# A change to a kernel

A Trainium2 kernel in raw Bass. Each change is traced through the code before it is run; then its result is given, and at the end why.

## The inputs

From the reference program:

~~~python
D_MODEL = 1024
BATCH = 1
SEQ = 1024
DEPTH = 1
N_MIXERS = 2
MLA_HEADS = 16
Q_LORA = 384
KV_LORA = 256
QK_NOPE = 64
QK_ROPE = 32
V_HEAD = 64
ROPE_THETA = 10000.0
Q_BLOCK = 128
MLA_IN = Q_LORA + KV_LORA + QK_ROPE
POOL_WINDOWS = (2, 4, 8, 16)
POOL_GROUPS = len(POOL_WINDOWS)
POOL_GROUP_DIM = D_MODEL // POOL_GROUPS
MOE_GROUPS = 4
EXPERTS_PER_GROUP = 8
N_EXPERTS = MOE_GROUPS * EXPERTS_PER_GROUP
MOE_TOP_K = 2
EXPERT_FF = D_MODEL // 4
DN_ALPHA = (2.0 * DEPTH) ** 0.25
DN_BETA = (8.0 * DEPTH) ** -0.25
LN_EPS = 1e-5
RMS_EPS = 1e-6
N_MLA_LAYERS = (DEPTH + N_MIXERS - 1) // N_MIXERS
N_POOL_LAYERS = DEPTH // N_MIXERS
kernel_name = 'hybrid_mla_pool_hmoe_deepnorm_adaln'
_drawn_inputs = setup_inputs
def setup_inputs(seed: int = 0) -> dict:
    key = jax.random.key(seed)
    ks = jax.random.split(key, 24)
    f32 = jnp.float32
    def nrm(k, shape, scale):
        return jax.random.normal(k, shape, f32) * scale
    offsets = jax.random.randint(ks[2], (BATCH, 1), 0, 1024, dtype=jnp.int32)
    positions = (offsets + jnp.arange(SEQ, dtype=jnp.int32)[None, :]).astype(jnp.int32)
    return {
        'x': nrm(ks[0], (BATCH, SEQ, D_MODEL), 1.0),
        'c': nrm(ks[1], (BATCH, D_MODEL), 1.0),
        'positions': positions,
        'w_mod': nrm(ks[3], (DEPTH, D_MODEL, 6 * D_MODEL), 0.5 * D_MODEL ** -0.5),
        'b_mod': nrm(ks[4], (DEPTH, 6 * D_MODEL), 0.01),
        'ln_g': 1.0 + nrm(ks[5], (DEPTH, 2, D_MODEL), 0.02),
        'ln_b': nrm(ks[6], (DEPTH, 2, D_MODEL), 0.01),
        'w_in': nrm(ks[7], (N_MLA_LAYERS, D_MODEL, MLA_IN), D_MODEL ** -0.5),
        'q_norm_g': 1.0 + nrm(ks[8], (N_MLA_LAYERS, Q_LORA), 0.02),
        'kv_norm_g': 1.0 + nrm(ks[9], (N_MLA_LAYERS, KV_LORA), 0.02),
        'w_uq': nrm(ks[10], (N_MLA_LAYERS, Q_LORA, MLA_HEADS * (QK_NOPE + QK_ROPE)), Q_LORA ** -0.5),
        'w_ukv': nrm(ks[11], (N_MLA_LAYERS, KV_LORA, MLA_HEADS * (QK_NOPE + V_HEAD)), KV_LORA ** -0.5),
        'w_o': nrm(ks[12], (N_MLA_LAYERS, MLA_HEADS * V_HEAD, D_MODEL), DN_BETA * (MLA_HEADS * V_HEAD) ** -0.5),
        'w_pool': nrm(ks[13], (N_POOL_LAYERS, POOL_GROUPS, POOL_GROUP_DIM, POOL_GROUP_DIM), DN_BETA * POOL_GROUP_DIM ** -0.5),
        'pool_scale': 1.0 + nrm(ks[14], (N_POOL_LAYERS, D_MODEL), 0.1),
        'w_group_router': nrm(ks[15], (DEPTH, D_MODEL, MOE_GROUPS), D_MODEL ** -0.5),
        'b_group_router': nrm(ks[16], (DEPTH, MOE_GROUPS), 0.01),
        'w_expert_router': nrm(ks[17], (DEPTH, D_MODEL, N_EXPERTS), D_MODEL ** -0.5),
        'b_expert_router': nrm(ks[18], (DEPTH, N_EXPERTS), 0.01),
        'w_gate': nrm(ks[19], (DEPTH, N_EXPERTS, D_MODEL, EXPERT_FF), D_MODEL ** -0.5),
        'w_up': nrm(ks[20], (DEPTH, N_EXPERTS, D_MODEL, EXPERT_FF), D_MODEL ** -0.5),
        'w_down': nrm(ks[21], (DEPTH, N_EXPERTS, EXPERT_FF, D_MODEL), DN_BETA * EXPERT_FF ** -0.5),
    }
def setup_inputs(seed=0):
    import zlib
    import numpy as np
    out = dict(_drawn_inputs(seed))
    spreads = {}
    factors = {'b_mod': 4.036,
     'ln_b': 3.02,
     'q_norm_g': 8.0,
     'kv_norm_g': 6.839,
     'b_group_router': 7.327,
     'b_expert_router': 5.462}
    for name, (base, spread) in spreads.items():
        noise = np.random.default_rng([zlib.crc32(name.encode()), seed]).standard_normal(out[name].shape)
        drawn = base * np.exp(spread * noise) if base else spread * noise
        out[name] = __import__('jax').numpy.asarray(drawn.astype(out[name].dtype))
    for name, factor in factors.items():
        out[name] = (out[name] * factor).astype(out[name].dtype)
    return out
~~~

## The kernel

This version passes the check below. Parts that the changes do not touch are left out, as marked.

~~~python
from contextlib import ExitStack
import numpy as np
import concourse.bass as bass
from concourse import mybir
F32, F32R, BF16, I32, U32 = mybir.dt.float32, mybir.dt.float32r, mybir.dt.bfloat16, mybir.dt.int32, mybir.dt.uint32
ALU = mybir.AluOpType
ACT = mybir.ActivationFunctionType
AX = mybir.AxisListType
P = 128
D = 1024
S = 1024
T = S // P
KD = D // P
H = 16
QL, KVL, NOPE, ROPE, VH = 384, 256, 64, 32, 64
HR = ROPE // 2
ZW = QL + KVL + ROPE
QH = NOPE + ROPE
KVH = NOPE + VH
# ... lines 20 to 25 left out
SCALE = float(QH) ** -0.5
# ... lines 27 to 35 left out
def build_trunk(nc, x, c, positions, w_mod, b_mod, ln_g, ln_b, w_in, q_norm_g, kv_norm_g, w_uq, w_ukv, w_o,
                w_gr, b_gr, w_er, b_er, w_gate, w_up, w_down, out):
    inv_freq = (1.0 / np.float32(10000.0) ** (np.arange(0, ROPE, 2, dtype=np.float32) / np.float32(ROPE))).astype(np.float32)
# ... lines 39 to 41 left out
    with ctx:
# ... lines 43 to 46 left out
        PS = ctx.enter_context(nc.psum_tensor("banks", [P, 8, 512], F32))
        start_of = {}
        def region(name, words):
            start_of[name] = (nc.sbuf_base + 31) // 32 * 32
            reg = sb(name, [P, words])
            assert nc.sbuf_base == start_of[name] + 4 * words
# ... lines 53 to 58 left out
        reg_up = region("reg_up", 3 * H * QH + 2 * H * KVH)
        reg_lat = region("reg_lat", 5 * D)
        reg_work = region("reg_work", 11264)
# ... lines 62 to 65 left out
        o_tok = reg_h[:].rearrange("p (t d) -> p t d", t=T)
        xa = o_tok
        acc = reg_mod[:]
        wuq_sb = reg_up[:, 0:3 * H * QH].rearrange("p (k n) -> p k n", k=3)
        wukv_sb = reg_up[:, 3 * H * QH:].rearrange("p (k n) -> p k n", k=2)
        qlatT = reg_lat[:, 0:3 * D].rearrange("p (k s) -> p k s", k=3)
        kvlatT = reg_lat[:, 3 * D:5 * D].rearrange("p (k s) -> p k s", k=2)
        g1p, A2, B2, Ga, Ba = (reg_lat[:, i * D:(i + 1) * D] for i in range(5))
        at = [0]
        def work(n):
            at[0] += n
            assert at[0] <= 11264
            return reg_work[:, at[0] - n:at[0]]
        win_sb = work(KD * ZW).rearrange("p (k n) -> p k n", k=KD)
        MOD_BUFS = 4
        mod_w = [reg_up[:, i * 2 * D:(i + 1) * 2 * D] for i in range(MOD_BUFS)]
        zs = [work(ZW) for _ in range(2)]
        sq_junk = work(QL)
        k_rope = work(T * ROPE).rearrange("p (t r) -> p t r", t=T)
        k_rot = work(T * ROPE).rearrange("p (t r) -> p t r", t=T)
        rope_k = work(4 * T * HR).rearrange("p (a t r) -> p a t r", a=4, t=T)
        at[0] = 0
        work(4 * S)
        kT_hi = [parts_at(f"kT_hi{i}", "reg_work", i * S, [P, S]) for i in range(2)]
        qT_hi = [parts_at(f"qT_hi{i}", "reg_work", (2 + i) * S, [P, S]) for i in range(2)]
        kT_lo = [parts_at(f"kT_lo{i}", "reg_klo", i * S, [P, S]) for i in range(2)]
        qT_lo = [parts_at(f"qT_lo{i}", "reg_mod", i * S, [P, S]) for i in range(2)]
        v_h = [work(T * VH).rearrange("p (t d) -> p t d", t=T) for _ in range(2)]
        k_h = work(T * NOPE).rearrange("p (t d) -> p t d", t=T)
        q_h = work(T * QH).rearrange("p (t d) -> p t d", t=T)
        rope_tmp = work(4 * T * HR).rearrange("p (a t r) -> p a t r", a=4, t=T)
        probs = [work(S) for _ in range(2)]
        pT = [work(S).rearrange("p (b q) -> p b q", b=T) for _ in range(2)]
        at[0] = 0
        work(2 * D)
        oT_hi = [parts_at(f"oT_hi{i}", "reg_work", i * D, [P, KD, P]) for i in range(2)]
        oT_lo = [parts_at(f"oT_lo{i}", "reg_mod", i * D, [P, KD, P]) for i in range(2)]
        wo_hi = parts_at("wo_hi", "reg_up", 0, [P, KD, D])
# ... lines 104 to 117 stand in the diff
        lng2, lnb2 = reg_lat[:, 0:D], reg_lat[:, D:2 * D]
        te_cmp = reg_lat[:, 2 * D:2 * D + E]
        place = reg_lat[:, 4 * D:4 * D + T * E].rearrange("p (t e) -> p t e", e=E)
        picked = reg_lat[:, 4 * D + T * E:4 * D + 3 * T * E].rearrange("p (a t e) -> p a t e", a=TOPK, e=E)
        hot = reg_x[:, 7 * D:7 * D + TOPK * T * E].rearrange("p (a t e) -> p a t e", a=TOPK, t=T)
        hot_in = reg_x[:, 0:TOPK * T * P].rearrange("p (a t j) -> p a t j", a=TOPK, t=T)
        hot_dv = reg_x[:, 2 * D:2 * D + TOPK * T * 2 * TILES_MAX].rearrange("p (a n j) -> p a n j", n=TOPK * T, a=2)
        over = reg_x[:, 7 * D + TOPK * T * E:7 * D + 3 * T * E].rearrange("p (e t) -> p e t", t=T)
        wgu = [reg_mod[:, 0:KD * 2 * FF].rearrange("p (k n) -> p k n", k=KD),
               reg_up[:, 0:KD * 2 * FF].rearrange("p (k n) -> p k n", k=KD)]
        wdn = [reg_mod[:, KD * 2 * FF:KD * 2 * FF + 2 * D].rearrange("p (k n) -> p k n", k=2),
# ... lines 129 to 131 left out
        ident = sb("ident", [P, P])
        ones = sb("ones", [P, P])
# ... lines 134 to 213 left out
        mod_done = sem("mod_done")
# ... lines 215 to 233 left out
        krT_done = sem("krT_done")
        krT_out = sem("krT_out")
        krT_lo = sem("krT_lo")
# ... lines 237 to 239 left out
        oT_rest = sem("oT_rest")
        proj_done = sem("proj_done")
        proj_out = sem("proj_out")
        q_rot = sem("q_rot")
        s_done = sem("s_done")
        max_done = sem("max_done")
        exp_done = sem("exp_done")
# ... lines 247 to 249 left out
        o_done = sem("o_done")
        o_out = sem("o_out")
        bc_done = sem("bc_done")
        bc_out = sem("bc_out")
        ld_ln = sem("ld_ln")
        ld_ln2 = sem("ld_ln2")
        ld_xs = [sem(f"ld_xs{i}") for i in range(2)]
        oT_done = sem("oT_done")
# ... lines 258 to 314 left out
        MOD_STEPS = 3 * KD
        PROJ = 8
        POOL_ADDS = 2
        @block.sync
        def _(sp):
# ... lines 320 to 323 left out
            def load_mod(n):
                if n >= MOD_BUFS:
                    sp.wait_ge(mod_done, n - MOD_BUFS + 1)
                sec, k = n // KD, n % KD
                sp.dma_start(mod_w[n % MOD_BUFS], wm[:, k, sec * 2 * D:(sec + 1) * 2 * D]).then_inc(ld_mod[n % MOD_BUFS], 16)
# ... lines 329 to 331 left out
            sp.dma_start(acc[0:1, 0:2 * D], b_mod[:, 0:2 * D]).then_inc(ld_bmod[0], 16)
# ... lines 333 to 338 left out
            sp.dma_start(acc[0:1, 2 * D:], b_mod[:, 2 * D:]).then_inc(ld_bmod[1], 16)
            with nc.allow_non_contiguous_dma(reason="three vectors of at most 1024 elements"):
                sp.dma_start(qg_col[:], q_norm_g.rearrange("o (k p) -> p (o k)", p=P)).then_inc(ld_small, 16)
                sp.dma_start(kvg_col[:], kv_norm_g.rearrange("o (k p) -> p (o k)", p=P)).then_inc(ld_small, 16)
                sp.dma_start(pos_i[:], positions.rearrange("o (t p) -> p (o t)", p=P)).then_inc(ld_small, 16)
            sp.dma_start(w_rt[:, :, 0:G], w_gr[0].rearrange("(k p) n -> p k n", p=P)).then_inc(ld_small, 16)
            sp.dma_start(w_rt[:, :, G:], w_er[0].rearrange("(k p) n -> p k n", p=P)).then_inc(ld_small, 16)
            sp.dma_start(b_rt[:, 0:G], b_gr.broadcast_to([P, G])).then_inc(ld_small, 16)
            sp.dma_start(b_rt[:, G:], b_er.broadcast_to([P, E])).then_inc(ld_small, 16)
            for n in range(KD, MOD_STEPS):
                load_mod(n)
            sp.wait_ge(mod_done, MOD_STEPS)
            sp.dma_start(wuq_sb, w_uq[0].rearrange("(k p) n -> p k n", p=P)).then_inc(ld_up, 16)
# ... lines 352 to 361 stand in the diff
                if t >= 1:
                    sp.wait_ge(h2_done, t)
                    sp.dma_start(h2_rows[(t - 1) * P:t * P, :], h2[(t - 1) % 2]).then_inc(h2_stored[(t - 1) % 2], 16)
            sp.wait_ge(h2_done, T)
            sp.dma_start(h2_rows[(T - 1) * P:, :], h2[(T - 1) % 2]).then_inc(h2_stored[(T - 1) % 2], 16)
            sp.wait_ge(tiles_known, 1)
            rounds_less = sp.value_load(rounds_i[0:1, 1:2], min_val=T - 2, max_val=TILES_MAX // 2 - 2)
            def expert(j):
                return sp.value_load(te_i[0:1, bass.ds(j, 1)], min_val=0, max_val=E - 1)
            def load_gate_up(e, b):
                for w, at0 in ((w_gate, 0), (w_up, FF)):
# ... lines 373 to 408 left out
        @block.tensor
        def _(pe):
            def mm(o, a, b, start, stop):
                return nc.tensor.matmul(o, a, b, start=start, stop=stop, skip_group_check=True)
            pe.wait_ge(consts, 1)
            def xT_group(g):
                half, k = g // KD, g % KD
                pe.wait_ge(ld_x[half], 16)
                if g >= 4:
                    pe.wait_ge(xT_out, g - 3)
                for t in range(4):
# ... lines 420 to 432 stand in the diff
            def z_tile(t):
                b = 2 * (t % 2)
                if t >= 2:
                    pe.wait_ge(z_out, t - 1)
                for lo, hi in ((0, 512), (512, ZW)):
                    for k in range(KD):
                        ins = mm(PS[:, b + lo // 512, 0:hi - lo], hT[:, k, t * P:(t + 1) * P],
                                 win_sb[:, k, lo:hi], k == 0, k == KD - 1)
                ins.then_inc(z_done, 1)
            def zn_tile(t):
# ... lines 443 to 445 left out
                for j in range(5):
                    bank, off = (4, j) if j < 3 else (5, j - 3)
                    ins = nc.tensor.transpose(PS[:, bank, off * P:(off + 1) * P], zs[t % 2][:, j * P:(j + 1) * P], ident[:])
                ins.then_inc(znT_done, 1)
            z_tile(0)
            for g in range(KD, 2 * KD):
                xT_group(g)
# ... lines 453 to 456 left out
            def mm_parts(o, a_hi, a_lo, b_hi, b_lo, start, stop):
                mm(o, a_hi, b_hi, start, False)
                mm(o, a_hi, b_lo, False, False)
                return mm(o, a_lo, b_hi, False, stop)
            def project(m, hn, hp):
                bank = proj_bank(hn, m)
                if isinstance(hn, int) and hn == 0:
                    if m < 2:
                        pe.wait_ge(znT_out, 4 + 4 * m)
                    if m == 2:
                        pe.wait_ge(z_out, T)
                    if m >= 4:
                        pe.wait_ge(proj_out, m - 1 if m < 6 else m - 3)
                else:
                    pe.wait_ge(proj_out, hn * PROJ + m)
                    if m == 0 or m > 4:
                        pe.wait_ge(lo_out, hn * 4 + max(m - 4, 0))
                half = m % 2
                if m < 2:
                    for t in range(4):
                        for k in range(3):
                            ins = mm(PS[:, bank, t * QH:(t + 1) * QH], qlatT[:, k, (half * 4 + t) * P:(half * 4 + t + 1) * P],
                                     wuq_sb[:, k, bass.ds(hn * QH, QH)], k == 0, k == 2)
                elif m < 4:
                    for t in range(4):
                        for k in range(2):
                            ins = mm(PS[:, bank, t * KVH:(t + 1) * KVH], kvlatT[:, k, (half * 4 + t) * P:(half * 4 + t + 1) * P],
                                     wukv_sb[:, k, bass.ds(hn * KVH, KVH)], k == 0, k == 1)
                elif m < 6:
                    pe.sem_inc(k_turn, 1)
                    for t in range(4):
                        ins = nc.tensor.transpose(PS[0:NOPE, bank, t * P:(t + 1) * P], k_h[:, half * 4 + t, :], ident[:])
                else:
                    if m == 6:
                        pe.wait_ge(q_rot, hn + 1)
                    for t in range(4):
                        ins = nc.tensor.transpose(PS[0:QH, bank, t * P:(t + 1) * P], q_h[:, half * 4 + t, :], ident[:])
                ins.then_inc(proj_done, 1)
            def scores(h, hp, i):
                b, w = 2 * (i % 2), (i + 1) * P
                if not (isinstance(h, int) and h == 0 and i < 2):
                    pe.wait_ge(exp_done, h * T + (i - 1))
                if i == 0:
                    pe.wait_ge(lo_out, h * 4 + 4)
                qs = slice(i * P, (i + 1) * P)
                at0, lo = score_start(i), 0
                while lo < w:
                    bank, off = b + (at0 + lo) // 512, (at0 + lo) % 512
                    hi = min(w, lo + 512 - off)
                    mm_parts(PS[:, bank, off:off + hi - lo], qT_hi[hp][0:QH, qs], qT_lo[hp][0:QH, qs],
                             kT_hi[hp][0:QH, lo:hi], kT_lo[hp][0:QH, lo:hi], True, hi < w)
                    if hi == w:
                        ins = mm(PS[:, bank, off + hi - lo - P:off + hi - lo], ident_bf[:], causal_bf[:], False, True)
                    lo = hi
                ins.then_inc(s_done, 1)
            def turn(h, i):
                pe.wait_ge(exp_done, h * T + (i + 1))
                for g in range(1 if i < 4 else 2):
                    n = group_at(i) + g
                    if not (isinstance(h, int) and h == 0 and n < 2):
                        pe.wait_ge(pT_out, h * 12 + (n - 1))
                    for k in range(4 * g, min(4 * g + 4, i + 1)):
                        ins = nc.tensor.transpose(PS[:, 4 + n % 2, (k % 4) * P:(k % 4 + 1) * P],
                                                  probs[i % 2][:, k * P:(k + 1) * P], ident[:])
                    ins.then_inc(pT_done, 1)
            def values(h, hp, i):
                pe.wait_ge(pT_out, h * 12 + (group_at(i) + (1 if i < 4 else 2)))
                if not (isinstance(h, int) and h == 0 and i == 0):
                    pe.wait_ge(o_out, h * T + i)
# ... lines 526 to 531 stand in the diff
                        project(i, h + 1, 1 - hp)
# ... lines 533 to 538 stand in the diff
                        turn(h - 1, T - 1)
                    if i >= 2:
                        values(h, hp, i - 2)
                    elif not first:
                        values(h - 1, 1 - hp, T - 2 + i)
# ... lines 544 to 585 stand in the diff
                    if t >= 2:
                        pe.wait_ge(yo_used, t - 1)
                cols = slice(half * 512, (half + 1) * 512)
                for k in range(KD):
                    ins = mm_parts(PS[:, 2 + 2 * (t % 2) + half, :], oT_hi[t % 2][:, k, :], oT_lo[t % 2][:, k, :],
                                   wo_hi[:, k, cols], wo_lo[:, k, cols], k == 0, k == KD - 1)
                if half == 1:
                    ins.then_inc(yo_done, 1)
            def turn_h2(t):
                pe.wait_ge(h2_done, t + 1)
                for half in range(2):
                    if t == 0 and half == 0:
                        pe.wait_ge(bc_out, 8)
                    elif t >= 1:
                        pe.wait_ge(lg_out if half == 0 else h2T_out, t if half == 0 else 2 * t)
                    for k in range(4):
                        ins = nc.tensor.transpose(PS[:, 6 + half, k * P:(k + 1) * P],
                                                  h2[t % 2][:, (half * 4 + k) * P:(half * 4 + k + 1) * P], ident[:])
                    ins.then_inc(h2T_done, 1)
            def route(t):
                pe.wait_ge(h2T_out, 2 * t + 2)
# ... lines 607 to 613 stand in the diff
                out_proj(t, 0)
# ... lines 615 to 624 stand in the diff
            route(T - 1)
            pe.wait_ge(member_done, 1)
            for t in range(T):
                for u in range(t + 1):
                    mm(PS[:, 0, t * E:(t + 1) * E], before_bf[:] if u == t else ones_bf[:], member[:, u, :], u == 0, u == t)
            for u in range(T):
                ins = mm(PS[:, 1, 0:E], ones_bf[:], member[:, u, :], u == 0, u == T - 1)
            ins.then_inc(rank_done, 1)
            pe.wait_ge(te_in, 1)
            mm(PS[0:1, 5, 0:P], te_col[:], ident[:], True, True).then_inc(te_turned, 1)
            for n in range(TOPK * T):
                if n % 4 == 0:
                    pe.wait_ge(hot_done, n // 4 + 1)
                ins = mm(PS[:, 2, 0:TILES_MAX], hot_in[:, n // T, n % T, :], hot_dv[:, 0, n, :], n == 0, n == TOPK * T - 1)
            ins.then_inc(idx_acc, 1)
            pe.wait_ge(hot_weighed, 1)
            for n in range(TOPK * T):
                ins = mm(PS[:, 3, 0:TILES_MAX], hot_in[:, n // T, n % T, :], hot_dv[:, 1, n, :], n == 0, n == TOPK * T - 1)
# ... lines 643 to 645 left out
            def turn_rows(i, b):
# ... lines 647 to 651 left out
                for half in range(2):
                    for k in range(4):
                        ins = nc.tensor.transpose(PS[:, half, k * P:(k + 1) * P], rows[:, half * 4 + k, :], ident[:])
                ins.then_inc(xgT_done, 1)
            def hidden(i, b):
# ... lines 657 to 659 left out
                for k in range(KD):
                    ins = mm(PS[:, 2 + b, :], xgT[b][:, k, :], wgu[b][:, k, :], k == 0, k == KD - 1)
                ins.then_inc(hid_done, 1)
            def turn_hidden(i, b):
                pe.wait_ge(he_done, i * 2 + (b + 1))
                for k in range(2):
                    ins = nc.tensor.transpose(PS[:, 4, k * P:(k + 1) * P], he[b].rearrange("p (q k) -> p k q", k=2)[:, k, :], ident[:])
                ins.then_inc(heT_done, 1)
            def down(i, b):
# ... lines 669 to 671 left out
                for half in range(2):
                    for k in range(2):
                        ins = mm(PS[:, 6 + half, :], heT[b][:, k, :], wdn[b][:, k, half * 512:(half + 1) * 512], k == 0, k == 1)
# ... lines 675 to 690 left out
        def _(act):
# ... lines 692 to 703 left out
            for t in range(T):
# ... lines 705 to 712 left out
                for j in range(5):
                    src = PS[:, 4, j * P:(j + 1) * P] if j < 3 else PS[:, 5, (j - 3) * P:(j - 2) * P]
                    dst = qlatT[:, j, t * P:(t + 1) * P] if j < 3 else kvlatT[:, j - 3, t * P:(t + 1) * P]
                    gw = qg_col[:, j:j + 1] if j < 3 else kvg_col[:, j - 3:j - 2]
                    ins = nc.scalar.activation(dst, src, ACT.Copy, scale=gw)
                ins.then_inc(znT_out, 1)
            def copy_out(m, hn, hp):
                act.wait_ge(proj_done, hn * PROJ + (m + 1))
                half, bank = m % 2, proj_bank(hn, m)
                ts = slice(half * 4, half * 4 + 4)
                if m < 2:
                    ins = nc.scalar.activation(q_h[:, ts, :], PS[:, bank, 0:4 * QH].rearrange("p (t d) -> p t d", t=4), ACT.Copy)
                elif m < 4:
                    src = PS[:, bank, :].rearrange("p (t d) -> p t d", t=4)
                    nc.scalar.activation(k_h[:, ts, :], src[:, :, 0:NOPE], ACT.Copy)
                    ins = nc.scalar.activation(v_h[hp][:, ts, :], src[:, :, NOPE:], ACT.Copy)
                elif m < 6:
                    ins = nc.scalar.activation(kT_hi[hp][0:NOPE, half * 512:(half + 1) * 512], PS[0:NOPE, bank, :], ACT.Copy)
                else:
                    ins = nc.scalar.activation(qT_hi[hp][0:QH, half * 512:(half + 1) * 512], PS[0:QH, bank, :], ACT.Copy, scale=SCALE)
                ins.then_inc(proj_out, 1)
            def softmax(h, hp, i):
# ... lines 735 to 738 left out
                at0 = score_start(i)
                nc.scalar.activation(probs[i % 2][:, 0:w], PS[:, b:b + 2, :].rearrange("p a n -> p (a n)")[:, at0:at0 + w], ACT.Exp,
                                     bias=neg_max[:, i:i + 1], accum_out=row_sum[:, hp * T + i:hp * T + i + 1]).then_inc(exp_done, 1)
            def head(h, hp, nxt):
                for i in range(T):
                    if nxt and i >= 4:
                        copy_out(i, h + 1, 1 - hp)
                    softmax(h, hp, i)
                    if nxt and i < 4:
                        copy_out(i, h + 1, 1 - hp)
                    if not nxt:
# ... lines 750 to 772 stand in the diff
                for half in range(2):
                    act.wait_ge(oT_done, 2 * t + half + 1)
                    nc.scalar.activation(oT_hi[t % 2][:, half * 4:half * 4 + 4, :],
                                         PS[:, half, :].rearrange("p (k q) -> p k q", k=4), ACT.Copy).then_inc(oT_out, 1)
            def h2T_copy(t):
                act.wait_ge(std_in, t + 1)
                nc.scalar.activation(std[:, t:t + 1], mv[:, t, 1:2], ACT.Sqrt, bias=eps_ln[:]).then_inc(std_done, 1)
                for half in range(2):
                    act.wait_ge(h2T_done, 2 * t + half + 1)
                    if half == 0 and t >= 1:
                        act.wait_ge(lg_done, t)
                    nc.scalar.activation(h2T[:, half * 4:half * 4 + 4, :],
                                         PS[:, 6 + half, :].rearrange("p (k q) -> p k q", k=4), ACT.Copy).then_inc(h2T_out, 1)
# ... lines 786 to 797 left out
            def rows_out(i, b):
                act.wait_ge(xgT_done, i * 2 + (b + 1))
                nc.scalar.activation(xgT[b][:, 0:4, :], PS[:, 0, :].rearrange("p (k q) -> p k q", k=4), ACT.Copy).then_inc(xgT_outA, 1)
# ... lines 801 to 818 left out
        def _(dve):
# ... lines 820 to 825 left out
            dve_.memset(acc[:, 0:2 * D], 0.0).then_inc(acc_zero, 1)
            dve_.memset(acc[:, 2 * D:], 0.0).then_inc(acc_zero, 1)
# ... lines 828 to 832 left out
            def mod_step(n):
                sec, k = n // KD, n % KD
                a = acc[:, sec * 2 * D:(sec + 1) * 2 * D]
                dve.wait_ge(ld_mod[n % MOD_BUFS], 16 * (n // MOD_BUFS + 1))
                if n >= 1:
                    dve.wait_ge(mod_done, n)
                dve_.scalar_tensor_tensor(out=a, in0=mod_w[n % MOD_BUFS], scalar=c_act[:, k:k + 1], in1=a,
                                          op0=ALU.mult, op1=ALU.add).then_inc(mod_done, 1)
# ... lines 841 to 856 left out
                then(dve_.scalar_tensor_tensor(out=ang[:], in0=turns[:], scalar=-part, in1=ang[:], op0=ALU.mult, op1=ALU.add))
            then(dve_.tensor_scalar(turns[:], ang[:], float(np.pi / 2), None, ALU.add))
            then(dve_.tensor_scalar(cos_t[:], turns[:], float(np.pi), -TWO_PI, ALU.is_gt, ALU.mult))
            then(dve_.tensor_tensor(turns[:], turns[:], cos_t[:], ALU.add))
            then(dve_.tensor_scalar(turns[:], turns[:], PI_F, -PI_F, ALU.min, ALU.max))
            dve_.tensor_scalar(ang[:], ang[:], PI_F, -PI_F, ALU.min, ALU.max).then_inc(ang_done, 1)
            for t in range(T):
                dve.wait_ge(z_done, t + 1)
                if t >= 2:
                    dve.wait_ge(znT_done, t - 1)
                b = 2 * (t % 2)
# ... lines 868 to 874 stand in the diff
                dve_.tensor_scalar(zs[t % 2][:, 0:QL], zs[t % 2][:, 0:QL], rrms[:, t, 0:1], None, ALU.mult)
                dve_.tensor_scalar(zs[t % 2][:, QL:QL + KVL], zs[t % 2][:, QL:QL + KVL], rrms[:, t, 1:2], None,
                                   ALU.mult).then_inc(zn_done, 1)
            def row_max(h, i):
                dve.wait_ge(s_done, h * T + (i + 1))
                b, w, at0 = 2 * (i % 2), (i + 1) * P, score_start(i)
                dve_.tensor_reduce(neg_max[:, i:i + 1], PS[:, b:b + 2, :].rearrange("p a n -> p (a n)")[:, at0:at0 + w], AX.X, ALU.max,
                                   negate=True).then_inc(max_done, 1)
            def turned(h, i):
                for g in range(1 if i < 4 else 2):
                    n = group_at(i) + g
                    dve.wait_ge(pT_done, h * 12 + (n + 1))
                    if g == 0 and not (isinstance(h, int) and h == 0 and i < 2):
                        dve.wait_ge(o_done, h * T + (i - 1))
                    k0, k1 = 4 * g, min(4 * g + 4, i + 1)
                    dve_.tensor_copy(pT[i % 2][:, k0:k1, :],
                                     PS[:, 4 + n % 2, 0:(k1 - k0) * P].rearrange("p (k q) -> p k q", k=k1 - k0)).then_inc(pT_out, 1)
            def rest(m, hn, hp):
                dve.wait_ge(proj_out, hn * PROJ + (m + 1))
                half, bank = m % 2, proj_bank(hn, m)
                cols = slice(half * 512, (half + 1) * 512)
                if m < 6:
                    ins = dve_.tensor_tensor(kT_lo[hp][0:NOPE, cols], PS[0:NOPE, bank, :], kT_hi[hp][0:NOPE, cols].bitcast(F32), ALU.subtract)
                else:
                    ins = dve_.scalar_tensor_tensor(out=qT_lo[hp][0:QH, cols], in0=PS[0:QH, bank, :], scalar=SCALE,
                                                    in1=qT_hi[hp][0:QH, cols].bitcast(F32), op0=ALU.mult, op1=ALU.subtract)
                ins.then_inc(lo_out, 1)
            def finish(h, hp, i):
                dve.wait_ge(exp_done, h * T + (i + 1))
                dve_.reciprocal(inv_sum[:, i:i + 1], row_sum[:, hp * T + i:hp * T + i + 1]).then_inc(inv_done, 1)
                dve.wait_ge(o_done, h * T + (i + 1))
# ... lines 906 to 911 stand in the diff
                        rest(7, h + 1, 1 - hp)
                    row_max(h, i)
                    if nxt and 4 <= i < 7:
                        rest(i, h + 1, 1 - hp)
                    if i >= 1:
                        turned(h, i - 1)
                    elif not first:
                        turned(h - 1, T - 1)
                    if i >= 2:
                        finish(h, hp, i - 2)
                    elif not first:
                        finish(h - 1, 1 - hp, T - 2 + i)
# ... lines 924 to 943 stand in the diff
                    dve.wait_ge(oT_out, 2 * t + half + 1)
                    if t >= 2 and half == 0:
# ... lines 946 to 968 stand in the diff
            def normalise(t, r):
                dve_.bn_stats(bn[:, 0, :], r[:, 0:512])
                then(dve_.bn_stats(bn[:, 1, :], r[:, 512:D]))
                dve_.bn_aggr(mv[:, t, :], bn[:].rearrange("p a b -> p (a b)")).then_inc(std_in, 1)
                dve.wait_ge(std_done, t + 1)
                then(dve_.reciprocal(rstd[:, t:t + 1], std[:, t:t + 1]))
                then(dve_.tensor_scalar(r, r, mv[:, t, 0:1], rstd[:, t:t + 1], ALU.subtract, ALU.mult))
            def choose(t):
                dve.wait_ge(lg_done, t + 1)
                dve_.tensor_tensor(logits[:, t, :], PS[:, 6, 0:G + E], b_rt[:], ALU.add).then_inc(lg_out, 1)
# ... lines 979 to 990 left out
            for t in range(T):
# ... lines 992 to 1002 left out
                dve_.tensor_tensor(r, y, g1p, ALU.mult).then_inc(yo_used, 1)
# ... lines 1004 to 1009 left out
                then(dve_.tensor_tensor(h2[t % 2], r, A2, ALU.mult))
                dve_.tensor_tensor(h2[t % 2], h2[t % 2], B2, ALU.add).then_inc(h2_done, 1)
# ... lines 1012 to 1018 left out
            dve_.tensor_tensor(g_exp[:], logits[:, :, 0:G], g_top[:, :, 0:1].broadcast_to([P, T, G]), ALU.subtract)
            dve_.tensor_tensor(e_dif[:], e_top[:, :, 1], e_top[:, :, 0], ALU.subtract).then_inc(rt_exp_in, 1)
# ... lines 1021 to 1039 left out
            then(dve_.tensor_tensor_scan(tile_end[:], ones[:, 0:E], n_tiles[:], 0.0, ALU.mult, ALU.add))
# ... lines 1041 to 1049 left out
            then(dve_.tensor_tensor(base[:], tile_end[:], n_tiles[:], ALU.subtract))
# ... lines 1051 to 1066 left out
            for n in range(0, TOPK * T, 4):
                a, ts = n // T, slice(n % T, n % T + 4)
# ... lines 1069 to 1094 left out
            def result_out(i, b):
                dve.wait_ge(ye_done, i * 2 + (b + 1))
                dve.wait_ge(y_free, i * 2 + (b + 1))
                dve_.scalar_tensor_tensor(out=y_e[b], in0=PS[:, 6:8, :].rearrange("p a n -> p (a n)"),
                                          scalar=slot_w[:, bass.ds(i * 2 + b, 1)], in1=g2p, op0=ALU.mult, op1=ALU.mult).then_inc(ye_out, 1)
# ... lines 1100 to 1141 left out
        def _(pool):
# ... lines 1143 to 1148 left out
            g_.memset(ident[:], 0.0)
            g_.memset(ones[:], 1.0)
# ... lines 1151 to 1153 left out
            for m in (ident, ident_bf):
# ... lines 1155 to 1169 left out
            x1, x2 = k_rope[:, :, 0:HR], k_rope[:, :, HR:ROPE]
# ... lines 1171 to 1174 left out
            g_.tensor_tensor(k_rot[:, :, 0:HR], rope_k[:, 0], rope_k[:, 1], ALU.subtract)
            g_.tensor_tensor(k_rot[:, :, HR:ROPE], rope_k[:, 2], rope_k[:, 3], ALU.add).then_inc(krot_done, 1)
            def rotate(h):
                pool.wait_ge(proj_out, h * PROJ + 2)
                q1, q2 = q_h[:, :, NOPE:NOPE + HR], q_h[:, :, NOPE + HR:QH]
# ... lines 1180 to 1184 left out
                g_.tensor_tensor(q1, rope_tmp[:, 0], rope_tmp[:, 1], ALU.subtract)
                g_.tensor_tensor(q2, rope_tmp[:, 2], rope_tmp[:, 3], ALU.add).then_inc(q_rot, 1)
            with pool.Fori(0, H) as h:
                rotate(h)
            for t in range(T):
                pool.wait_ge(h2_done, t + 1)
                pool.wait_ge(oT_done, 2 * t + 2)
                then(g_.tensor_tensor(xa[:, t, :], r_buf[t % 2], Ga, ALU.mult))
                g_.tensor_tensor(xa[:, t, :], xa[:, t, :], Ba, ALU.add).then_inc(xa_done, 1)
# ... lines 1194 to 1272 left out
~~~

## The check

Each version is built for the chip and then run in the instruction-level simulator with its race detector on. The run must end, and the outputs must be finite and agree with the reference within bounds. A version can fail by a data race, a semaphore race, a deadlock, NaN or inf, wrong values, a read of memory that it has not written, or a refusal by the build. The simulator fills memory that was never written with NaN and refuses most reads of bytes that still belong to an earlier tile.

## Change 1, to the kernel above

~~~diff
--- before.py
+++ after.py
@@ -104,14 +104,16 @@
         wo_lo = parts_at("wo_lo", "reg_x", 0, [P, KD, D])
         h2T = work(D).rearrange("p (k q) -> p k q", k=KD)
         xs = [work(D) for _ in range(2)]
+        g2p = work(D)
         r_buf = [work(D) for _ in range(2)]
         h2 = [work(D) for _ in range(2)]
-        g2p = work(D)
         at[0] = 0
         xg = [work(D) for _ in range(2)]
         xgT = [work(D).rearrange("p (k q) -> p k q", k=KD) for _ in range(2)]
         he = [work(FF) for _ in range(2)]
         heT = [work(FF).rearrange("p (k q) -> p k q", k=2) for _ in range(2)]
+        assert at[0] == 5 * D
+        work(D)
         sil = [work(FF) for _ in range(2)]
         y_e = [work(D) for _ in range(2)]
         assert at[0] <= 9 * D
@@ -352,10 +354,12 @@
             sp.dma_start(wukv_sb, w_ukv[0].rearrange("(k p) n -> p k n", p=P)).then_inc(ld_up, 16)
             sp.wait_ge(xT_done, 16)
             sp.dma_start(wo_sb, w_o[0].rearrange("(k p) n -> p k n", p=P)).then_inc(ld_wo, 16)
-            sp.wait_ge(o_done, H * T)
+            sp.wait_ge(proj_done, H * PROJ)
             sp.dma_start(Ga, ln_g[0, 0:1, :].broadcast_to([P, D])).then_inc(ld_ln, 16)
             sp.dma_start(Ba, ln_b[0, 0:1, :].broadcast_to([P, D])).then_inc(ld_ln, 16)
             for t in range(T):
+                if t == 0:
+                    sp.wait_ge(o_done, H * T)
                 if t >= 2:
                     sp.wait_ge(std_in, t - 1)
                 sp.dma_start(xs[t % 2], x_t[:, t, :]).then_inc(ld_xs[t % 2], 16)
@@ -420,13 +424,11 @@
                     ins = nc.tensor.transpose(PS[:, 4 + g % 4, t * P:(t + 1) * P],
                                               x_tok[:, half * 4 + t, k * P:(k + 1) * P], ident[:])
                 ins.then_inc(xT_done, 1)
-            for g in range(4):
-                xT_group(g)
             pe.wait_ge(mod_done, KD)
             for j in range(2 * KD):
                 ins = mm(PS[:, 0, j:j + 1], acc[:, j * P:(j + 1) * P], ones[:, 0:1], True, True)
             ins.then_inc(cols_done, 1)
-            for g in range(4, KD):
+            for g in range(KD):
                 xT_group(g)
             pe.wait_ge(ld_win, 16)
             pe.wait_ge(xT_out, KD)
@@ -526,6 +528,22 @@
                 for k in range(i + 1):
                     ins = mm(PS[:, 7, 0:VH], pT[i % 2][:, k, :], v_h[hp][:, k, :], k == 0, k == i)
                 ins.then_inc(o_done, 1)
+            def mod_row(m):
+                sec, half = (2, 4, 3, 5)[m // 2], m % 2
+                if m == 0:
+                    pe.wait_ge(mod_done, MOD_STEPS)
+                else:
+                    pe.wait_ge(bc_out, m)
+                mm(PS[:, 6, :], ones[:], acc[:, sec * D + half * 512:sec * D + half * 512 + 512], True, True).then_inc(bc_done, 1)
+            def turn_o(t):
+                pe.wait_ge(o_out, (H - 1) * T + t + 1)
+                for half in range(2):
+                    if t >= 1:
+                        pe.wait_ge(oT_rest, 2 * t - 1 + half)
+                    for k in range(4):
+                        ins = nc.tensor.transpose(PS[:, half, k * P:(k + 1) * P],
+                                                  o_tok[:, t, (half * 4 + k) * P:(half * 4 + k + 1) * P], ident[:])
+                    ins.then_inc(oT_done, 1)
             def head(h, hp, first, nxt):
                 for i in range(T):
                     if nxt and i == 7:
@@ -533,6 +551,8 @@
                     scores(h, hp, i)
                     if nxt and i < 7:
                         project(i, h + 1, 1 - hp)
+                    if not nxt:
+                        mod_row(i)
                     if i >= 1:
                         turn(h, i - 1)
                     elif not first:
@@ -544,42 +564,24 @@
             pe.wait_ge(ld_up, 32)
             project(0, 0, 0)
             zn_tile(T - 1)
-            for m in range(1, 4):
-                project(m, 0, 0)
             pe.wait_ge(krot_done, 1)
             for half in range(2):
                 for t in range(4):
                     ins = nc.tensor.transpose(PS[0:ROPE, half, t * P:(t + 1) * P], k_rot[:, half * 4 + t, :], ident[:])
             ins.then_inc(krT_done, 1)
-            for m in range(4, PROJ):
+            for m in range(1, PROJ):
                 project(m, 0, 0)
             head(0, 0, True, True)
             with pe.Fori(0, (H - 2) // 2) as hh:
                 for q in range(2):
                     head(hh * 2 + (1 + q), 1 - q, False, True)
             head(H - 1, 1, False, False)
+            pe.wait_ge(exp_done, (H - 1) * T + T - 1)
+            turn_o(0)
             turn(H - 1, T - 1)
             values(H - 1, 1, T - 2)
             values(H - 1, 1, T - 1)
-            pe.wait_ge(o_out, H * T)
-            pe.wait_ge(mod_done, MOD_STEPS)
-            def mod_row(m):
-                sec, half = (2, 4, 3, 5)[m // 2], m % 2
-                if m >= 2:
-                    pe.wait_ge(bc_out, m - 1)
-                mm(PS[:, 6 + m % 2, :], ones[:], acc[:, sec * D + half * 512:sec * D + half * 512 + 512],
-                   True, True).then_inc(bc_done, 1)
-            mod_row(0)
-            mod_row(1)
             pe.wait_ge(wo_rest, KD)
-            def turn_o(t):
-                for half in range(2):
-                    if t >= 1:
-                        pe.wait_ge(oT_rest, 2 * t - 1 + half)
-                    for k in range(4):
-                        ins = nc.tensor.transpose(PS[:, half, k * P:(k + 1) * P],
-                                                  o_tok[:, t, (half * 4 + k) * P:(half * 4 + k + 1) * P], ident[:])
-                    ins.then_inc(oT_done, 1)
             def out_proj(t, half):
                 if half == 0:
                     pe.wait_ge(oT_rest, 2 * t + 2)
@@ -607,7 +609,6 @@
                 for k in range(KD):
                     ins = mm(PS[:, 6, 0:G + E], h2T[:, k, :], w_rt[:, k, :], k == 0, k == KD - 1)
                 ins.then_inc(lg_done, 1)
-            turn_o(0)
             for t in range(T):
                 if t + 1 < T:
                     turn_o(t + 1)
@@ -615,10 +616,7 @@
                 if t >= 2:
                     route(t - 2)
                 out_proj(t, 1)
-                if t == 0:
-                    for m in range(2, 8):
-                        mod_row(m)
-                else:
+                if t >= 1:
                     turn_h2(t - 1)
             route(T - 2)
             turn_h2(T - 1)
@@ -750,23 +748,24 @@
                         if i == 0:
                             act.wait_ge(ld_wo, 16)
                         nc.scalar.activation(wo_hi[:, i, :], wo_sb[:, i, :], ACT.Copy).then_inc(wo_split, 1)
-            for m in range(4):
+            copy_out(0, 0, 0)
+            act.wait_ge(krT_done, 1)
+            for half in range(2):
+                cols = slice(half * 512, (half + 1) * 512)
+                nc.scalar.activation(kT_hi[0][NOPE:QH, cols], PS[0:ROPE, half, :], ACT.Copy)
+                ins = nc.scalar.activation(probs[0][NOPE:QH, cols], PS[0:ROPE, half, :], ACT.Copy)
+            ins.then_inc(krT_out, 1)
+            for m in range(1, PROJ):
                 copy_out(m, 0, 0)
-            act.wait_ge(krT_done, 1)
-            for q in (1, 0):
-                for half in range(2):
-                    nc.scalar.activation(kT_hi[q][NOPE:QH, half * 512:(half + 1) * 512], PS[0:ROPE, half, :], ACT.Copy)
-                    if q == 0:
-                        ins = nc.scalar.activation(probs[0][NOPE:QH, half * 512:(half + 1) * 512], PS[0:ROPE, half, :], ACT.Copy)
-            ins.then_inc(krT_out, 1)
-            for m in range(4, PROJ):
-                copy_out(m, 0, 0)
+            nc.scalar.activation(kT_hi[1][NOPE:QH, :], probs[0][NOPE:QH, :], ACT.Copy).then_inc(krT_out, 1)
+            act.wait_ge(krT_out, 2)
+            act.wait_ge(krT_lo, 1)
             head(0, 0, True)
             with act.Fori(0, (H - 2) // 2) as hh:
                 for q in range(2):
                     head(hh * 2 + (1 + q), 1 - q, True)
             head(H - 1, 1, False)
-            act.wait_ge(o_done, H * T)
+            act.wait_ge(s_done, H * T)
             def oT_copy(t):
                 if t >= 2:
                     act.wait_ge(yo_done, t - 1)
@@ -868,7 +867,7 @@
                 z_flat = PS[:, b:b + 2, :].rearrange("p a n -> p (a n)")
                 dve_.tensor_copy(k_rope[:, t, :], z_flat[:, QL + KVL:ZW])
                 dve_.tensor_copy(zs[t % 2][:, 0:QL + KVL], z_flat[:, 0:QL + KVL]).then_inc(z_out, 1)
-                for n in range(KD + 6 + 2 * t, min(KD + 8 + 2 * t, MOD_STEPS)):
+                for n in range(KD + 6 + 3 * t, min(KD + 9 + 3 * t, MOD_STEPS)):
                     mod_step(n)
                 dve.wait_ge(rms_done, t + 1)
                 then(dve_.reciprocal(rrms[:, t, :], rms[:, t, :]))
@@ -906,6 +905,23 @@
                 dve.wait_ge(inv_done, h * T + (i + 1))
                 dve_.tensor_scalar(o_tok[:, i, bass.ds(h * VH, VH)], PS[:, 7, 0:VH], inv_sum[:, i:i + 1], None,
                                    ALU.mult).then_inc(o_out, 1)
+            def mod_row(m):
+                half = slice((m % 2) * 512, (m % 2) * 512 + 512)
+                src = PS[:, 6, :]
+                dve.wait_ge(bc_done, m + 1)
+                if m < 2:
+                    ins = dve_.tensor_scalar(g1p[:, half], src, 1.0, None, ALU.add)
+                elif m < 4:
+                    if m == 2:
+                        dve.wait_ge(ld_ln, 32)
+                    dve_.scalar_tensor_tensor(out=A2[:, half], in0=src, scalar=1.0, in1=Ga[:, half], op0=ALU.add, op1=ALU.mult)
+                    ins = dve_.scalar_tensor_tensor(out=B2[:, half], in0=src, scalar=1.0, in1=Ba[:, half], op0=ALU.add, op1=ALU.mult)
+                elif m < 6:
+                    dve.wait_ge(bc_out, m - 1)
+                    ins = dve_.tensor_tensor(B2[:, half], src, B2[:, half], ALU.add)
+                else:
+                    ins = dve_.tensor_scalar(g2p[:, half], src, 1.0, None, ALU.add)
+                ins.then_inc(bc_out, 1)
             def head(h, hp, first, nxt):
                 for i in range(T):
                     if nxt and i == 7:
@@ -924,20 +940,18 @@
                     if not nxt:
                         dve.wait_ge(wo_split, i + 1)
                         dve_.tensor_tensor(wo_lo[:, i, :], wo_sb[:, i, :], wo_hi[:, i, :].bitcast(F32), ALU.subtract).then_inc(wo_rest, 1)
+                        mod_row(i)
             dve.wait_ge(krT_out, 1)
-            for q in range(2):
-                dve_.tensor_tensor(kT_lo[q][NOPE:QH, :], probs[0][NOPE:QH, :], kT_hi[q][NOPE:QH, :].bitcast(F32),
-                                   ALU.subtract).then_inc(krT_lo, 1)
+            dve_.tensor_tensor(kT_lo[0][NOPE:QH, :], probs[0][NOPE:QH, :], kT_hi[0][NOPE:QH, :].bitcast(F32),
+                               ALU.subtract).then_inc(krT_lo, 1)
             for m in range(4, PROJ):
                 rest(m, 0, 0)
+            dve.wait_ge(krT_lo, 1)
+            dve_.tensor_copy(kT_lo[1][NOPE:QH, :], kT_lo[0][NOPE:QH, :].bitcast(F32)).then_inc(krT_lo, 1)
             head(0, 0, True, True)
             with dve.Fori(0, (H - 2) // 2) as hh:
                 for q in range(2):
                     head(hh * 2 + (1 + q), 1 - q, False, True)
-            head(H - 1, 1, False, False)
-            turned(H - 1, T - 1)
-            finish(H - 1, 1, T - 2)
-            finish(H - 1, 1, T - 1)
             def oT_rests(t):
                 for half in range(2):
                     ks = slice(half * 4, half * 4 + 4)
@@ -946,23 +960,11 @@
                         dve.wait_ge(yo_done, t - 1)
                     dve_.tensor_tensor(oT_lo[t % 2][:, ks, :], PS[:, half, :].rearrange("p (k q) -> p k q", k=4),
                                        oT_hi[t % 2][:, ks, :].bitcast(F32), ALU.subtract).then_inc(oT_rest, 1)
+            head(H - 1, 1, False, False)
             oT_rests(0)
-            dve.wait_ge(ld_ln, 32)
-            for m in range(8):
-                half = slice((m % 2) * 512, (m % 2) * 512 + 512)
-                src = PS[:, 6 + m % 2, :]
-                dve.wait_ge(bc_done, m + 1)
-                if m < 2:
-                    ins = dve_.tensor_scalar(g1p[:, half], src, 1.0, None, ALU.add)
-                elif m < 4:
-                    dve_.scalar_tensor_tensor(out=A2[:, half], in0=src, scalar=1.0, in1=Ga[:, half], op0=ALU.add, op1=ALU.mult)
-                    ins = dve_.scalar_tensor_tensor(out=B2[:, half], in0=src, scalar=1.0, in1=Ba[:, half], op0=ALU.add, op1=ALU.mult)
-                elif m < 6:
-                    dve.wait_ge(bc_out, m - 1)
-                    ins = dve_.tensor_tensor(B2[:, half], src, B2[:, half], ALU.add)
-                else:
-                    ins = dve_.tensor_scalar(g2p[:, half], src, 1.0, None, ALU.add)
-                ins.then_inc(bc_out, 1)
+            turned(H - 1, T - 1)
+            finish(H - 1, 1, T - 2)
+            finish(H - 1, 1, T - 1)
             dve.wait_ge(bc_out, 8)
             then(dve_.tensor_scalar(Ga, Ga, ALPHA, None, ALU.mult))
             then(dve_.tensor_scalar(Ba, Ba, ALPHA, None, ALU.mult))
~~~

### Trace

1. The hunks in order.
   - Layout: `g2p` moves before `r_buf`, and the expert map skips one D.
   - SP: `Ga`/`Ba` load after `proj_done`, `xs` after `o_done`.
   - PE start: xT groups 0 to 3 follow the column matmuls.
   - PE: `mod_row` uses bank 6 inside the last head, and `turn_o` gets its own `o_out` wait.
   - PE: krT transposes (banks 0, 1) precede project 1, and `turn_o(0)` precedes the last `turn`.
   - ACT: krT copies come earlier, the second key buffer is copied from `probs[0]`, and `s_done` replaces `o_done`.
   - DVE: mod steps go three per tile, `mod_row` joins the head, `kT_lo[1]` is copied, and `oT_rests(0)` precedes the last `turned`.

2. Layout in words. `oT_hi` is 0 to 2048, `h2T` to 3072, `xs` to 5120, `g2p` 5120 to 6144, `r_buf` to 8192 and `h2` to 10240, the same total as before.
   In the attention map `k_h` is 5120 to 5632, `q_h` to 6400, `rope_tmp` to 6912, `probs` to 8960 and `pT` to 11008.
   So `g2p` lies on `k_h` and `q_h`, and is now written during head 15, at m=6 and 7. Are these still read then? Their readers are project 4 to 7 and `rotate`. Head 15's projections are issued in head 14, and `scores(15,0)` waits for `lo_out` 64, behind project 7. `rotate(15)` precedes project 6 through `q_rot`. DVE writes `g2p` after `bc_done` 7, later still on PE. The reuse is ordered.

3. Expert map: `xg` and `xgT` fill 4D; `he` and `heT` add 512 words each, which makes 5D, so the new assert holds. `work(D)` skips `g2p`; `sil` ends at 6.5D and `y_e` at 8.5D, within 9D. `sil` and `y_e` shift by D together with `r_buf` and `h2`, so each covers the same old buffers as before. Nothing printed writes 5D to 6D after `g2p`.

4. SP: `proj_done` reaches 16*8 = 128 when PE has made its last projection. `Ga` and `Ba` lie at 3D to 5D of `reg_lat`, on `kvlatT`, read only by projections, so the loads are safe. DVE waits for `ld_ln` 32, the full count of both DMAs. `xs` (3072 to 5120) covers `qT_hi[1]` and `v_h`; the wait for `o_done` 128 still stands before `xs[0]`.

5. PE start. The column matmuls need `mod_done` 8, which earlier stood before groups 4 to 7. Could DVE's first eight steps need an xT group? The printed `mod_step` waits only for `ld_mod` and its own count; the lines that call the first steps are left out. Bank 0 does not meet banks 4 to 7, and `xT_out` g-3 still guards reuse.

6. Mod steps: t=0 runs 14 to 16, t=1 17 to 19, t=2 20 to 22, t=3 only 23, t=4 onward an empty range. The old first trip also began at 14, so no step is lost. SP refills buffer n%4 after `mod_done` n-3, which these steps feed.

7. krT in banks 0 and 1. Their last z tile is 6; `zn_tile(7)` and `krot_done` come after DVE's copies. Does project 1 to 3 or a later one collide? `proj_bank` is left out. In the old order krT followed project 2 and 3 with only the `krot_done` wait, and project 4 to 7 wait for no krT copy, which fits banks other than 0 and 1. The next printed write to bank 0 is `scores(0,0)`, after `lo_out` 4, which follows `proj_out` 8, behind ACT's krT copies.
   Deadlock: ACT does `copy_out(0)`, fed by `project(0)` earlier on PE, then waits for `krT_done`; Pool's key rotation shows no wait on a projection. `project(1)` wants `znT_out` 8, already given by ACT's loop. The queue moves.

8. The early writes: `kT_hi[0]` covers `win_sb`, whose z reads are finished. `probs[0]` (6912 to 7936) covers `sq_junk`, `k_rope`, `k_rot` and part of `rope_k`; Pool's reads precede `krot_done` and PE's reads precede `krT_done`.

9. ACT then copies `probs[0]` to `kT_hi[1]` with no direct wait on `krT_out` 1. Is this an unordered read after write on one engine? Between them, `copy_out(1)` increments `proj_out` to 2 after the krT copies; project 4 waits for `proj_out` 3, and ACT waits for `proj_done` 5. The skill's PSUM page calls ScalarE a strict FIFO with increments fired on completion, so this chain carries the earlier copies; `k_h` is likewise covered by the increment on the `v_h` copy. Ordered.
   `softmax(0,0)` overwrites `probs[0]` after `krT_out` 2 and `krT_lo` 1, which cover ACT's and DVE's reads.

10. DVE: `krT_lo` 1 is awaited before `kT_lo[0]` is copied to `kT_lo[1]`. The source is an already rounded remainder, so copying it changes no value. `kT_hi[1]` comes from the F32 copy of the same transposes. `scores(1,0)` waits for `lo_out` 8, behind both writes.

11. `mod_row` in head 15. Before m=0, could bank 6 still be read by `rest(7)` of head 15? `scores(15,0)` waits for `lo_out` 64, which that rest gives, and it waited for `proj_out`. For m≥1 the wait for `bc_out` m covers the single bank. `acc` is read at 2D to 6D; `qT_lo` uses 0 to 2D.
    Cycle test: PE trip 1 waits for `bc_out` 1, the end of DVE trip 0, which needs `turn(14,7)` and `values(14,6)`, both in PE trip 0. Trip 4: `bc_out` 4 needs DVE trip 3, hence `turn(2)` and `values(1)`, issued in PE trip 3. Trip 7 needs `turn(5)` and `values(4)` from trip 6. `wo_split` needs only ACT's softmax of that trip. No cycle.
    `g1p`, `A2` and `B2` cover `qlatT`, dead by PE order; at m=4, `bc_out` 3 covers the first half of `B2`.

12. Tail. `turn_o(0)` writes banks 0 and 1; scores 6 used them and `exp_done` 127 proves its softmax read. `o_out` 121 is `finish(15,0)`, so all columns of tile 0 are written. ACT's `s_done` 128 frees `kT_hi[1]` for `oT_hi[1]`. `oT_lo` covers `qT_lo`, also behind that wait.
    DVE waits in `oT_rests(0)` for ACT's copy, fed by `turn_o(0)`, which needs only DVE trip 2. PE's later `values(15,7)` waits for `turned(15,7)`, after `oT_rests(0)`. It terminates, provided the left-out ACT loop begins with `oT_copy(0)`.

13. The removed wait `o_out` 128: `turn_o(t)` now waits for 121+t. Banks 2 and 3 are freed by `exp_done` 128 in `turn(15,7)`, banks 4 and 5 by `pT_out` in `values(15,7)`. Bank 7 is next written in `turn_h2(0)`, after `h2_done`, itself behind `finish(15,7)`. `r_buf` and `h2` over `probs` and `pT` are written by DVE after `o_done` 128.

14. No fault was found. The riskiest new access is the `g2p` write on `k_h`/`q_h` while attention runs; it is closed by `dve.wait_ge(bc_done, m + 1)` ahead of the write, since `mod_row` on PE follows project 4 to 7 and, through `q_rot`, `rotate(15)`. The remaining doubt lies in left-out lines, chiefly `proj_bank` and the head of the DVE program. The forecast is a pass.

Verdict before the run: it passes the check (chance of passing: 86 in 100).

### Result

The version passed the check.

## Why change 1 passed

A near version failed with a data race:

~~~text
RaceCondition: Single-core race (core 0)
WRITE(reg_work) without proper synchronization with prior op READ(reg_work) which is Activation instruction #98, but this WRITE is only synchronized with Activation instructions through #97.
Prior Instruction I-2953 : ACT Activation out=[dt.float32r@kT_hi1_50_set+65536:[[1024, 32], [1, 1024]]] in=[dt.float32@reg_work_set+727808:[[11264, 32], [1, 1024]], 0, 1, 0] func=ActivationFunctionType.Copy  update:S[krT_out]++1
[cut]
~~~

From that version to this one:

~~~diff
--- before.py
+++ after.py
@@ -759,5 +759,6 @@
                 copy_out(m, 0, 0)
             nc.scalar.activation(kT_hi[1][NOPE:QH, :], probs[0][NOPE:QH, :], ACT.Copy).then_inc(krT_out, 1)
-            act.wait_ge(krT_lo, 2)
+            act.wait_ge(krT_out, 2)
+            act.wait_ge(krT_lo, 1)
             head(0, 0, True)
             with act.Fori(0, (H - 2) // 2) as hh:
~~~

The easiest place to break is the reuse of `probs[0]`. Rows `NOPE:QH` of it hold the rotated keys. ACT reads them once more in `nc.scalar.activation(kT_hi[1][NOPE:QH, :], probs[0][NOPE:QH, :], ACT.Copy)`, and `softmax(0, 0)` then overwrites them. DVE also reads them, for `kT_lo[0]`.

The near version waited only for `krT_lo` 2. Both increments of that semaphore are DVE's, and the second copy takes `kT_lo[0]` after `krT_lo` 1, so neither follows ACT's own copy. The message names that copy as Activation #98. Its source offset 727808 is 64 × 11264 + 6912, row 64 of `probs[0]`, and the write was ordered only through #97. The message does not name the writer; it is likely the `Exp` of `softmax(0, 0)`, and #97 likely `copy_out(7)`, reached through `proj_out` and `krT_lo` 2.

`act.wait_ge(krT_out, 2)` counts #98's own increment, and `act.wait_ge(krT_lo, 1)` covers DVE's only read of those rows.

If that writer is right, the message gives the rule for ScalarE: the checker wants a completion wait or an explicit drain even between two instructions of this one engine, where the first reads bytes that the second overwrites, as here. The PSUM skill page calls ScalarE a strict FIFO; whether the missing wait would harm a chip was not run.

The trace in hindsight. Step 9 decided it: it placed the overwrite of `probs[0]` after `krT_out` 2 and `krT_lo` 1 and said whose reads each covers, which is the line the near version lacked. Step 14 ranked the `g2p` reuse as riskier; step 2 closes that soundly.

Three steps hold a false statement; no conclusion depends on one. Step 8 says `probs[0]` "covers `sq_junk`"; `sq_junk` is words 6720 to 7104 and `probs[0]` starts at 6912, so it covers only the last 192 of 384 words. In the same step `kT_hi[0]` lies on only the first 1024 of the 5376 words of `win_sb`. Step 11 says that `wo_split` needs only ACT's softmax of that trip; in trip 0 it also stands behind `act.wait_ge(ld_wo, 16)`, a load that SP starts after `xT_done` 16, so no cycle arises. Step 12 says that `turn_o(0)` needs only DVE trip 2; that holds for its `o_out` 121, but PE reaches it behind `mod_row(7)`, which waits for `bc_out` 7, and behind `exp_done` 127, and these need DVE's trip 6, still ahead of `oT_rests(0)`.

Step 7 rested on the left-out `proj_bank`, step 5 on the left-out first mod steps, and step 12 on the left-out ACT loop. The pass settles these three in the simulator only.

To carry over. When a change parks data in a buffer that the same engine later overwrites, check that a wait or an explicit drain before the overwrite covers every reader, directly or through a chain of waits, the engine's own last read included; another engine's semaphore does this only if its increment follows that read.
